# A change to a kernel

A Trainium2 kernel in Tile. Each change is traced through the code before it is run; then its result is given, and at the end why.

## The inputs

From the reference program:

~~~python
D_MODEL = 1024
BATCH = 1
SEQ = 1024
DEPTH = 1
GRID_W = 64
CTX_LEN = 256
D_SSM = D_MODEL // 2
SSM_GROUP_CH = 16
SSM_GROUPS = D_SSM // SSM_GROUP_CH
SSM_STATE = 64
D_POOL = D_MODEL // 2
POOL_WINDOWS = (2, 4, 8, 16)
POOL_GROUP_CH = D_POOL // len(POOL_WINDOWS)
FFN_HIDDEN = ((8 * D_MODEL // 3 + 255) // 256) * 256
RMS_EPS = 1e-6
DT_MIN = 1e-3
DT_MAX = 1e-1
kernel_name = "hybrid_s5_pool_prefix_dit_block"
_drawn_inputs = setup_inputs
def setup_inputs(seed: int = 0) -> dict:
    key = jax.random.key(seed)
    ks = jax.random.split(key, 28)
    f32 = jnp.float32
    def nrm(k, shape, scale):
        return jax.random.normal(k, shape, f32) * scale
    G, P, CH = SSM_GROUPS, SSM_STATE, SSM_GROUP_CH
    n_idx = jnp.arange(P, dtype=f32)
    return {
        "x": nrm(ks[0], (BATCH, SEQ, D_MODEL), 1.0),
        "c": nrm(ks[1], (BATCH, D_MODEL), 1.0),
        "ctx": nrm(ks[2], (BATCH, CTX_LEN, D_MODEL), 1.0),
        "c_ctx": nrm(ks[3], (D_MODEL,), 1.0),
        "w_mod": nrm(ks[4], (DEPTH, D_MODEL, 6 * D_MODEL), 0.5 * D_MODEL ** -0.5),
        "b_mod": nrm(ks[5], (DEPTH, 6 * D_MODEL), 0.01),
        "norm1_g": 1.0 + nrm(ks[6], (DEPTH, D_MODEL), 0.05),
        "norm2_g": 1.0 + nrm(ks[7], (DEPTH, D_MODEL), 0.05),
        "w_in": nrm(ks[8], (DEPTH, D_MODEL, D_SSM + D_POOL + 2 * D_MODEL), D_MODEL ** -0.5),
        "s5_a_re": -0.5 + nrm(ks[9], (DEPTH, 2, G, P), 0.01),
        "s5_a_im": math.pi * n_idx + nrm(ks[10], (DEPTH, 2, G, P), 0.01),
        "s5_log_dt": jax.random.uniform(ks[11], (DEPTH, 2, G), f32, math.log(DT_MIN), math.log(DT_MAX)),
        "s5_b_re": nrm(ks[12], (DEPTH, 2, G, P, CH), (2 * CH) ** -0.5),
        "s5_b_im": nrm(ks[13], (DEPTH, 2, G, P, CH), (2 * CH) ** -0.5),
        "s5_c_re": nrm(ks[14], (DEPTH, 2, G, CH, P), (2 * P) ** -0.5),
        "s5_c_im": nrm(ks[15], (DEPTH, 2, G, CH, P), (2 * P) ** -0.5),
        "s5_d": nrm(ks[16], (DEPTH, D_SSM), 0.5),
        "w_glu": nrm(ks[17], (DEPTH, D_SSM, D_SSM), D_SSM ** -0.5),
        "b_glu": nrm(ks[18], (DEPTH, D_SSM), 0.01),
        "pool_w": nrm(ks[19], (DEPTH, len(POOL_WINDOWS), POOL_GROUP_CH, POOL_GROUP_CH), POOL_GROUP_CH ** -0.5),
        "pool_scale": 1.0 + nrm(ks[20], (DEPTH, D_POOL), 0.1),
        "w_branch_a": nrm(ks[21], (DEPTH, D_SSM, D_MODEL), D_SSM ** -0.5),
        "w_branch_b": nrm(ks[22], (DEPTH, D_POOL, D_MODEL), D_POOL ** -0.5),
        "w_out": nrm(ks[23], (DEPTH, D_MODEL, D_MODEL), D_MODEL ** -0.5),
        "w_ffn_in": nrm(ks[24], (DEPTH, D_MODEL, 2 * FFN_HIDDEN), D_MODEL ** -0.5),
        "w_ffn_out": nrm(ks[25], (DEPTH, FFN_HIDDEN, D_MODEL), FFN_HIDDEN ** -0.5),
        "final_norm_g": 1.0 + nrm(ks[26], (D_MODEL,), 0.05),
    }
def setup_inputs(seed=0):
    import zlib
    import numpy as np
    out = dict(_drawn_inputs(seed))
    spreads = {}
    factors = {'ctx': 64.0,
     'c_ctx': 64.0,
     'b_mod': 5.765,
     'norm1_g': 6.41,
     'norm2_g': 3.575,
     's5_a_re': 64.0,
     's5_a_im': 64.0,
     's5_log_dt': 64.0,
     's5_b_re': 64.0,
     's5_b_im': 64.0,
     's5_c_re': 64.0,
     's5_c_im': 64.0,
     'w_glu': 8.0,
     'b_glu': 64.0,
     'pool_scale': 3.741}
    for name, (base, spread) in spreads.items():
        noise = np.random.default_rng([zlib.crc32(name.encode()), seed]).standard_normal(out[name].shape)
        drawn = base * np.exp(spread * noise) if base else spread * noise
        out[name] = __import__('jax').numpy.asarray(drawn.astype(out[name].dtype))
    for name, factor in factors.items():
        out[name] = (out[name] * factor).astype(out[name].dtype)
    return out
~~~

## The kernel

This version passes the check below. Parts that the changes do not touch are left out, as marked.

~~~python
import math
from collections import deque
from contextlib import ExitStack
import numpy as np
import concourse.bass as bass
import concourse.tile as tile
from concourse import mybir
from concourse.masks import make_identity
F32 = mybir.dt.float32
F32R = mybir.dt.float32r
I32 = mybir.dt.int32
AF = mybir.ActivationFunctionType
OP = mybir.AluOpType
D = 1024
# ... lines 15 to 19 left out
def half_pi_parts():
    parts, rest = [], math.pi / 2
    for _ in range(4):
# ... lines 23 to 34 left out
class Weights:
# ... lines 36 to 75 left out
    def take(self, ahead=1):
# ... lines 77 to 79 left out
        for _ in range(ahead - len(self.ready)):
            self.prep()
        return w
class Kernel:
# ... lines 84 to 90 left out
    def pool(self, name, side="left", bufs=1, space=None):
        kw = {"space": space} if space is not None else {"side": side, "reuse_waits": "tile"}
        return self.tc.tile_pool(name=name, bufs=bufs, **kw)
    def tmp(self):
        return self.const.tile([128, 512], F32, name="tmp", bufs=3)
    def raw(self):
        return self.wp.tile([128, 2048], F32, name="raw", bufs=2)
    def wt(self):
        return self.wp.tile([128, 1024], F32R, name="wt", bufs=5)
    def psum(self):
        return self.ps.tile([128, 512], F32, name="ps")
# ... lines 102 to 109 left out
    def rstd(self, pool, ss, n, tag, bufs=1):
        nc = self.nc
        new = lambda x: pool.tile([128, n], F32, name=tag + x, bufs=bufs)
        v, w, y, t = new("v"), new("w"), new("y"), new("t")
        nc.vector.tensor_scalar(v, ss, 1.0 / D, EPS, op0=OP.mult, op1=OP.add)
        nc.vector.tensor_scalar(w, ss, -0.5 / D, -0.5 * EPS, op0=OP.mult, op1=OP.add)
        nc.vector.tensor_scalar(y.bitcast(I32), v.bitcast(I32), -0.5, 1597463007.0,
                                op0=OP.mult, op1=OP.add)
        for _ in range(3):
# ... lines 119 to 125 left out
    def drain(self, n=None):
        while self.queue and (n is None or n > 0):
            self.queue.popleft()()
            if n is not None:
                n -= 1
    def run(self):
        tc, nc, es = self.tc, self.nc, self.es
        self.const = es.enter_context(self.pool("const"))
        self.wp = es.enter_context(self.pool("weights"))
        self.ps = es.enter_context(self.pool("ps", bufs=8, space=bass.MemoryType.PSUM))
        self.dram = es.enter_context(self.pool("scratch", space=bass.MemoryType.DRAM))
        es.enter_context(tc.manual_schedule())
# ... lines 138 to 148 left out
        hs, par, bpar = ExitStack(), ExitStack(), ExitStack()
        self.par = par.enter_context(self.pool("par", side="right"))
        self.bpar = bpar.enter_context(self.pool("bpar", side="right"))
        self.startup(hs)
        self.input_proj()
        bpar.close()
        vs = ExitStack()
        self.vp = vs.enter_context(self.pool("v"))
        self.sp = vs.enter_context(self.pool("span"))
# ... lines 158 to 162 left out
        self.section = {}
        eps = ExitStack()
        self.chunk_states(eps)
        for d in range(2):
            if f"W{d}" in self.dbg_outs:
                nc.sync.dma_start(self.dbg_outs[f"W{d}"][:, (1-d)*640:(9-d)*640], self.V[d][:, 1-d:9-d].rearrange("p a g b -> p (a g b)"))
        side = self.scan_steps()
        self.gate("b", 1, 2, side)
        self.flush_sections()
        eps.close()
        self.gate("b", 2, 8, side)
        with self.pool("fpool", side="right") as fp:
            loads = [self.f_loads(fp, m) for m in range(2)]
            self.gate("a", 0, 1, side)
            self.gate("a", 1, 2, side, 2)
            for _ in side:
                pass
            for d in range(2):
                if f"V{d}" in self.dbg_outs:
                    for i in range(9):
                        nc.sync.dma_start(self.dbg_outs[f"V{d}"][:, i * 512:i * 512 + 512].rearrange("p (g b) -> p g b", b=16), self.V[d][:, i, :, 0:16])
            for m in range(4):
                self.f_phase(fp, m, loads)
                if m == 1:
                    self.gate("a", 2, 3)
            if "yT" in self.dbg_outs:
                for m in range(4):
                    nc.sync.dma_start(self.dbg_outs["yT"][m * 128:m * 128 + 128], self.yT[m].rearrange("p t n -> p (t n)"))
        par.close()
        vs.close()
        self.ap1 = es.enter_context(self.pool("acts1", side="right"))
        self.bp = es.enter_context(self.pool("bpool", side="right"))
        self.late_gates()
        hs.close()
        self.ap2 = es.enter_context(self.pool("acts2"))
        self.rp = es.enter_context(self.pool("rowsp"))
        merged = self.branches()
        self.ffn(*self.out_proj(merged))
    def weight_order(self):
        W = self.W8 = Weights(self)
        cols = lambda w, c, n: w[:, c:c + n].rearrange("(k p) m -> p k m", p=128)
        two = [(0, 0), (0, 128)]
        w_in = self.w_in[0]
        W.units += W.job([cols(w_in, 896, 128)], 8, 128, [(0, 0)])
        for c in list(range(0, 512, 256)) + list(range(2048, 3072, 256)) + list(range(1024, 2048, 256)):
            W.units += W.job([cols(w_in, c, 256)], 8, 256, two)
            if c == 1280:
                W.units += W.job([self.pool_w[0].rearrange("j c m -> c j m")], 4, 128, [(0, 0)])
        W.units += W.job([cols(self.w_glu[0], 0, 512)], 4, 512, [(0, i * 128) for i in range(4)])
        for c in range(0, D, 256):
            W.units += W.job([cols(w[0], c, 256) for w in (self.w_branch_b, self.w_branch_a)], 4, 256,
                             [(s, i) for i in (0, 128) for s in (0, 1)])
        for b in range(NB):
            g = W.job([cols(self.w_ffn_in[0], b * 256, 256)], 8, 256, two)
            u = W.job([cols(self.w_ffn_in[0], FFN + b * 256, 256)], 8, 256, two)
            W.units += [g[0], u[0], g[1], u[1]]
    def load_small(self, sp, i):
        nc = self.nc
        srcs = (((self.c[0], 8), (self.c_ctx, 8)),
                ((self.b_mod[0], 48), (self.norm1_g[0], 8)),
                ((self.norm2_g[0], 8), (self.pool_scale[0], 4), (self.b_glu[0], 4)))[i]
        self.rows[i] = sp.tile([sum(n for _, n in srcs), 128], F32, name=f"rows{i}")
        at = 0
        for src, n in srcs:
            nc.sync.dma_start(self.rows[i][at:at + n, :], src.rearrange("(k p) -> k p", p=128))
            at += n
        if i == 2:
            self.drow = sp.tile([8, 4, 32], F32, name="drow")
            nc.vector.memset(self.drow, 0.0)
            nc.sync.dma_start(self.drow[:, :, 0:16], self.s5_d[0].rearrange("(u g c) -> u g c", g=4, c=16))
    def constants(self):
        nc, const = self.nc, self.const
        self.ident = const.tile([128, 128], F32, name="ident")
        make_identity(nc, self.ident)
        self.ones = const.tile([128, 128], F32, name="ones")
        nc.vector.memset(self.ones, 1.0)
        self.sgn = const.tile([128, 1], F32, name="sgn")
        nc.vector.memset(self.sgn[0:64], -1.0)
        nc.vector.memset(self.sgn[64:128], 1.0)
        self.nsgn = const.tile([128, 1], F32, name="nsgn")
# ... lines 243 to 252 stand in the diff
        nc, rows = self.nc, self.rows[i]
        n, at = rows.shape[0], (0, 16, 72)[i]
        p = self.psum()
        nc.tensor.transpose(p[:, :n], rows, self.ident[:n, :n])
        if i == 0:
            nc.scalar.activation(self.cols[:, :n], p[:, :n], AF.Silu)
        else:
            nc.vector.tensor_copy(self.cols[:, at:at + n], p[:, :n])
        if i == 1:
            nc.vector.tensor_scalar(self.cols[:, 24:32], self.cols[:, 24:32], 1.0, None, op0=OP.add)
        if i == 2:
# ... lines 264 to 271 stand in the diff
        nc.gpsimd.iota(pos, pattern=[[1, 64]], base=0, channel_multiplier=0,
                       allow_small_or_imprecise_dtypes=True)
        self.inv = const.tile([128, 4, 64], F32, name="inv")
        lo = sp.tile([128, 64], F32, name="plo")
        for j, w in enumerate(WINDOWS):
            o = self.inv[:, j]
            nc.vector.tensor_scalar(lo, pos, float(-(w // 2)), 0.0, op0=OP.add, op1=OP.max)
            nc.vector.tensor_scalar(o, pos, float(w // 2), 64.0, op0=OP.add, op1=OP.min)
            nc.vector.tensor_tensor(o, o, lo, op=OP.subtract)
            nc.vector.reciprocal(o, o)
    def modulate(self, p, w, m, z, dst):
        nc = self.nc
        tmp = self.tmp()
        nc.scalar.activation(tmp[:, :w], p[:, :w], AF.Identity, scale=m[:, 2 + z:3 + z], bias=m[:, z:z + 1])
        nc.vector.tensor_copy(dst[0], tmp[:, :w])
# ... lines 287 to 311 stand in the diff
            nc.sync.dma_start(w, self.w_in[0, k * 128:k * 128 + 128, 512:896])
            slab_raw[k] = w
        def split_slab(k):
            t = self.wt()
            hi, lo = t[:, 0:384], t[:, 384:768]
            nc.scalar.activation(hi, slab_raw[k], AF.Copy)
            (nc.vector if k < 4 else nc.gpsimd).tensor_tensor(lo, slab_raw[k], hi.bitcast(F32), op=OP.subtract)
# ... lines 319 to 326 stand in the diff
                nc.vector.tensor_scalar(x3[:, t0 + i], x3[:, t0 + i], r[:, i:i + 1], None, op0=OP.mult)
# ... lines 328 to 347 stand in the diff
                nc.vector.tensor_scalar(m[:, 2:4], p[:, o + 2:o + 4], self.cols[:, 24 + kt:25 + kt],
                                        self.cols[:, 64 + kt:65 + kt], op0=OP.add, op1=OP.mult)
        def trans(kt, hh):
            p = self.psum()
            for i in range(4):
                nc.tensor.transpose(p[:, i * 128:i * 128 + 128], x3[:, 4 * hh + i, kt * 128:kt * 128 + 128], self.ident)
            dst = [a[:, kt, hh * 512:hh * 512 + 512] for a in self.h]
            self.modulate(p, 512, self.mods[:, kt], 0, dst)
        def mm(kt, q):
            wh, wl = slabs[kt]
            a = tuple(x[:, kt, q * 512:q * 512 + 512] for x in self.h)
# ... lines 359 to 468 stand in the diff
        self.s5_trans_b("c", 1)
        self.W8.load()
        for n in ("Pr", "Pi"):
            self.dbg(n, getattr(self, n).rearrange("p a b -> p (a b)"))
        self.W8.prep()
        st.close()
        self.mm_ub = mm
    def load_ctx(self):
        nc = self.nc
        self.xc = self.raw().rearrange("p (t d) -> p t d", t=2)
        for t in range(8):
            src = bass.AP(tensor=self.ctx.tensor, offset=self.ctx.offset + t * D,
                          ap=[[8 * D, 8], [64 * D, 4], [1, D]])
            nc.sync.dma_start(self.xc[(t % 4) * 32:(t % 4) * 32 + 32, t // 4], src)
    def scale_ctx(self, sp):
        nc = self.nc
        ss = sp.tile([128, 2, 2], F32, name="css")
        for t in range(2):
            for q in range(2):
                nc.scalar.activation(self.tmp(), self.xc[:, t, q * 512:q * 512 + 512], AF.Square,
                                     accum_out=ss[:, q, t:t + 1])
        nc.vector.tensor_tensor(ss[:, 0], ss[:, 0], ss[:, 1], op=OP.add)
        r = self.rstd(sp, ss[:, 0], 2, "rc")
        for t in range(2):
            nc.vector.tensor_scalar(self.xc[:, t], self.xc[:, t], r[:, t:t + 1], None, op0=OP.mult)
    def input_proj(self):
        nc = self.nc
        st = ExitStack()
        sp = st.enter_context(self.pool("inproj", side="right"))
        new_ut = lambda: sp.tile([128, 8, 160], F32, name="ut")
        ut = new_ut()
        hc = [sp.tile([128, 8, 256], F32R, name=f"hc{i}") for i in range(2)]
        pools = [self.pool_diff(sp, j) for j in range(4)]
        def begin(j, ps):
            next(pools[j])
            pools[j].send(ps)
        def chain(*gens):
            for g in gens:
                yield from g
        mats = chain(self.build_e(sp), self.build_f(sp))
        def pool_steps():
            for j in range(4):
                next(pools[j])
                yield
                if 1 <= j <= 2:
                    begin(j + 1, self.ub[j + 1])
                yield from pools[j]
        pooling = pool_steps()
        for q in range(2):
            self.mm_ub(6, q)
        for kt in range(8):
            if kt == 2:
                self.mm_ub(7, 0)
            if kt == 5:
                self.mm_ub(7, 1)
                begin(0, self.ub[0])
                begin(1, self.ub[1])
            p = self.psum()
            for t in range(2):
                nc.tensor.transpose(p[:, t * 128:t * 128 + 128], self.xc[:, t, kt * 128:kt * 128 + 128], self.ident)
            self.modulate(p, 256, self.mods[:, kt], 1, [b[:, kt] for b in hc])
            if kt >= 5:
                next(pooling, None)
        self.W8.load()
        def side():
            i = 0
            while True:
                next(mats, None)
                if i % 2:
                    next(pooling, None)
                i += 1
                yield
        side = side()
        self.ub.append(self.proj(None, side))
        for m in range(4):
            ps = self.proj(hc, side)
            ut = ut if m == 0 else new_ut()
            for q in range(2):
                nc.scalar.activation(ut[:, 4 - 4 * q:8 - 4 * q, 0:128][:, ::-1],
                                     ps[q].rearrange("p (t n) -> p t n", t=4), AF.Copy)
            nc.scalar.activation(ut[:, :, 128:160][:, ::-1], ps[2][:, :256].rearrange("p (t n) -> p t n", t=8), AF.Copy)
            nc.scalar.dma_start(self.uT[m], ut)
        for g in (mats, pooling):
            for _ in g:
                pass
        st.close()
    def proj(self, hc=None, side=None, ahead=1):
        wh, wl = self.W8.take(ahead)
        ps = [self.psum() for _ in range(3 if hc else 2)]
# ... lines 558 to 566 left out
    def pool_diff(self, ep, j):
# ... lines 568 to 571 left out
        up = ep.tile([128, 80, 16], F32, name="up", bufs=2)
# ... lines 573 to 579 left out
        while True:
            a, b = (1, 0) if width == 2 else (width // 4, width // 4)
            s = ep.tile([128, 80, 16], F32, name="s", bufs=3)
# ... lines 583 to 592 left out
        dn = ep.tile([128, 80, 16], F32, name="s", bufs=3)[:, 0:64].rearrange("p (t i) b -> p t i b", t=8)
# ... lines 594 to 606 left out
    def s5_trans_a(self):
        nc, par = self.nc, self.bpar
        p = self.psum()
        for i in range(3):
            nc.tensor.transpose(p[:, i * 64:i * 64 + 64], self.nat[:, i].rearrange("q s p -> q (s p)"),
                                self.ident[:64, :64])
# ... lines 613 to 629 left out
    def s5_trans_b(self, kind, hf):
        nc = self.nc
        own, exc = (self.own_exc[kind][:, i, :, hf * 8:hf * 8 + 8] for i in range(2))
        p = self.psum()
        for c in range(8):
            nc.tensor.transpose(p[:, c * 64:c * 64 + 64], self.nats[kind][hf * 8 + c], self.ident[:64, :64])
        v = p.rearrange("p (c q) -> p q c", c=8)
        if kind == "c":
            nc.scalar.activation(own, v, AF.Copy, scale=self.nsgn)
        else:
            nc.scalar.activation(own, v, AF.Copy)
        nc.scalar.activation(exc[0:64], v[64:128], AF.Copy)
        nc.scalar.activation(exc[64:128], v[0:64], AF.Copy)
# ... lines 643 to 653 left out
    def s5_discretize_a(self):
        N = 64
        par = self.bpar
# ... lines 657 to 789 left out
    def build_e(self, sp):
        nc = self.nc
        sh = [128, 4, 16, 8]
        before = None
        for i in range(17):
# ... lines 795 to 806 left out
            if before:
                e, dst = before
                p = self.psum()
                for g in range(4):
                    nc.tensor.transpose(p[:, g * 128:g * 128 + 128], e[:, g].rearrange("p c t -> p (c t)"), self.ident)
                et = sp.tile([128, 512], F32, name="out", bufs=2)
# ... lines 813 to 817 left out
    def ef_tiles(self, sp):
        return sp.tile([128, 576], F32, name="ef", bufs=4), sp.tile([128, 576], F32, name="eft", bufs=2)
    def build_f(self, sp):
        nc = self.nc
        sh = [128, 4, 9, 16]
        before, ends = None, None
        kb = {}
        bb = self.own_exc["b"].rearrange("p a q c -> p (a q c)")
        def end(u, p):
# ... lines 827 to 829 left out
            nc.vector.scalar_tensor_tensor(o, self.eyes, self.dcol[:, u:u + 1], o, op0=OP.mult, op1=OP.add)
            src = bass.AP(tensor=b.tensor, offset=b.offset, ap=[b.ap[0], [16, 8], [1, 128]])
            nc.sync.dma_start(self.Md[u // 2][:, :, u % 2], src)
        for i in range(18):
            u, d = i // 2, 1 - i % 2
            if i < 16:
                if d == 1:
                    kb[u] = sp.tile([128, 240], F32, name="kb", bufs=2)
# ... lines 838 to 850 left out
            if before:
# ... lines 852 to 855 left out
                p = self.psum()
                for g in range(4):
                    at = (bd * 32 + bu * 4 + g) * 16
                    nc.tensor.matmul(p[32 * g:32 * g + 32, 0:128], bb[:, at:at + 32],
                                     f[:, g, bd:bd + 8].rearrange("p s c -> p (s c)"),
                                     start=True, stop=True, skip_group_check=True)
# ... lines 862 to 868 left out
    def chunk_states(self, es):
        nc, vp = self.nc, self.vp
        self.V = V = [vp.tile([128, 9, 32, 20], F32, name=f"V{d}") for d in range(2)]
        ep = es.enter_context(self.pool("epool", side="right"))
        U, ET = {}, {}
        def load_u(m, q=nc.sync):
            U[m] = ep.tile([128, 8, 160], F32, name="U", bufs=3)
            q.dma_start(U[m], self.uT[m].rearrange("(g c) t n -> (c t) g n", g=8))
        def load_e(m, d, q=nc.sync):
            ET[m, d] = ep.tile([128, 8, 128], F32, name="ET", bufs=4)
# ... lines 879 to 885 left out
        sections = self.mod_sections((2,), self.work.rearrange("p a n -> p (a n)"),
                                     ep.tile([128, 2, 512], F32, name="eacc"))
        self.s5_powers()
        self.gate("b", 0, 1)
        for m in range(4):
            for d in range(2):
                for g0, n in ((0, 3), (3, 3), (6, 2)):
                    p = self.psum()
                    for i in range(n):
                        nc.tensor.matmul(p[:, i * 160:i * 160 + 160], ET[m, d][:, g0 + i], U[m][:, g0 + i],
                                         start=True, stop=True, skip_group_check=True)
# ... lines 897 to 907 left out
    def scan_steps(self):
        nc, sp, V = self.nc, self.sp, self.V
# ... lines 910 to 937 left out
        X = work[:, 0:4].rearrange("p (z i) (s q) -> p z (i s) q", z=2, q=64)
        tot = [V[0][:, 8], V[1][:, 0]]
        for lo, first, n in ((16, 0, 4), (0, 4, 15)):
            for d in range(2):
                src = tot[d][:, :, lo:lo + n] if d == 0 or n == 4 else tot[d][:, :, 1:16]
                x = X[:, 0, first:first + n, d * 32:d * 32 + 32].rearrange("p b g -> p g b")
                C.tensor_copy(x if d == 0 else x[:, :, ::-1], src)
            A.activation(X[0:64, 1, first:first + n], X[64:128, 0, first:first + n], AF.Copy)
            A.activation(X[64:128, 1, first:first + n], X[0:64, 0, first:first + n], AF.Copy)
# ... lines 947 to 949 left out
        for k in range(18):
            C.tensor_tensor(b, X[:, ::-1, k], self.AI[:, ::-8], op=OP.mult)
            C.tensor_tensor(a, X[:, :, k], ar, op=OP.mult)
            C.tensor_tensor(X[:, :, k + 1], X[:, :, k + 1], b, op=OP.add)
            C.tensor_tensor(X[:, :, k + 1], X[:, :, k + 1], a, op=OP.add)
# ... lines 955 to 957 left out
        for d in range(2):
            x, xs = (X[:, z, 3:19, d * 32:d * 32 + 32].rearrange("p b g -> p g b") for z in range(2))
# ... lines 960 to 974 left out
    def f_loads(self, fp, m):
        nc = self.nc
        Fw = fp.tile([128, 2, 8, 128], F32, name="Fw", bufs=2)
        nc.sync.dma_start(Fw, self.Fd[m])
        M = fp.tile([128, 4, 2, 128], F32, name="M", bufs=2)
        nc.sync.dma_start(M, self.Md[m].rearrange("(g c) t u n -> c t g u n", g=4)[0:16].rearrange(
            "c t g u n -> (c t) g (u n)").rearrange("p g (u n) -> p g u n", u=2))
        U = fp.tile([128, 8, 128], F32, name="U2", bufs=2)
        nc.sync.dma_start(U, self.uT[m].rearrange("(g c) t n -> (c t) g n", g=8)[:, :, 0:128])
        return Fw, M, U
    def f_phase(self, fp, m, loads):
# ... lines 986 to 988 left out
        for hf in range(2):
            p = self.psum()
            for i in range(4):
                g = hf * 4 + i
                o = p[:, i * 128:i * 128 + 128]
                nc.tensor.matmul(o, M[:, i, hf], U[:, g], start=True, stop=False, skip_group_check=True)
                for d in range(2):
                    nc.tensor.matmul(o, Fw[:, d, g], self.V[d][:, d:d + 8, m * 8 + g, 0:16],
                                     start=False, stop=(d == 1), skip_group_check=True)
# ... lines 998 to 1002 left out
    def at1(self, dt=F32R):
        return self.ap1.tile([128, 512], dt, name="a1", bufs=36)
    def at2(self, dt=F32R):
        return self.ap2.tile([128, 512], dt, name="a2", bufs=32)
    def ld(self, src=None):
        t = self.bp.tile([128, 512], F32, name="ld", bufs=7)
# ... lines 1009 to 1019 left out
    def mod_sections(self, todo, work=None, sums=None):
# ... lines 1021 to 1023 left out
        def load(i):
            if i < n:
                h, k = divmod(i, 8)
                c = todo[h // 2] * D + h % 2 * 512
                w[i] = self.ld() if work is None else work[:, i % 6 * 512:i % 6 * 512 + 512]
                nc.sync.dma_start(w[i], self.w_mod[0, k * 128:k * 128 + 128, c:c + 512])
        def finish(h):
            s, q = todo[h // 2], h % 2
            if q == 0:
                self.section[s] = self.const.tile([128, 8], F32, name=f"cols{s}")
            cols = self.section[s]
            p, a = self.psum(), acc.pop(h)[0]
            for j in range(4):
                nc.tensor.matmul(p[:, j:j + 1], a[:, j * 128:j * 128 + 128], self.ones[:, 0:1],
                                 start=(j == 0), stop=True, skip_group_check=True)
            b = 16 + s * 8 + q * 4
            nc.vector.tensor_tensor(cols[:, 4 * q:4 * q + 4], p[:, :4], self.cols[:, b:b + 4], op=OP.add)
            if q == 1 and s in (2, 5):
                nc.sync.dma_start(self.gd[s // 3].rearrange("(k p) -> p k", p=128), cols)
            if q == 1 and s == 4:
                nc.vector.tensor_scalar(cols, cols, 1.0, None, op0=OP.add)
                nc.vector.tensor_tensor(cols, cols, self.cols[:, 72:80], op=OP.mult)
        def flush(age=0):
            for h in [h for h, (_, i) in acc.items() if i is not None and at[0] - i >= age]:
                finish(h)
        self.flush_sections = flush
        def steps():
            for i in range(ahead):
                load(i)
            for i in range(n):
                at[0] = i
                h, k = divmod(i, 8)
                c = self.cols[:, k:k + 1]
# ... lines 1057 to 1067 left out
    def row(self, src, name):
        row = self.rp.tile([128, 1024], F32, name=name)
        self.nc.sync.dma_start(row, bass.AP(tensor=src.tensor, offset=src.offset, ap=[[0, 128], [1, D]]))
        return row
    def late_gates(self):
# ... lines 1073 to 1075 left out
        def tiles():
# ... lines 1077 to 1082 left out
            for i, (kind, j, q, _) in enumerate(srcs):
# ... lines 1084 to 1088 left out
        def pool_mm(j):
            ps = [self.psum() for _ in range(2)]
            self.mm3(ps, ph[:, j], pl[:, j], ds.pop(j), True, True)
            row = []
            for q in range(2):
                t = self.tmp()
                nc.vector.tensor_scalar(t, ps[q], self.cols[:, 80 + j:81 + j], None, op0=OP.mult)
# ... lines 1096 to 1114 left out
    def branch(self, acts, left, side=None):
        wh, wl = self.W8.take(min(2, left))
        ps = [self.psum() for _ in range(2)]
# ... lines 1118 to 1122 left out
    def branches(self):
        nc = self.nc
        ya = []
        for m in range(4):
# ... lines 1127 to 1130 left out
            for q in range(2):
                t, u = self.ld(), self.ld()
                nc.scalar.activation(t, ps[q], AF.Sigmoid, bias=self.cols[:, 84 + m:85 + m])
# ... lines 1134 to 1163 left out
    def out_proj(self, merged):
        nc, W = self.nc, self.W
        def mm(p, k, t, q):
            s = slice((t % 4) * 128, (t % 4) * 128 + 128)
            mh, ml = (a[:, s] for a in merged[k][t // 4])
            wh, wl = W[k, q]
            nc.tensor.matmul(p, mh, wh, start=(k == 0), stop=False)
            nc.tensor.matmul(p, mh, wl, start=False, stop=False)
            nc.tensor.matmul(p, ml, wh, start=False, stop=(k == 7))
        x1 = [[None, None] for _ in range(8)]
        xl = {}
        def load_x(t, q):
            src = bass.AP(tensor=self.x.tensor, offset=self.x.offset + t * D + q * 512,
                          ap=[[8 * D, 8], [64 * D, 16], [1, 512]])
            xl[t, q] = self.ld(src)
# ... lines 1179 to 1181 left out
        ps = [self.psum() for _ in range(8)]
        for k in range(8):
# ... lines 1184 to 1186 left out
            if k >= 6:
                load_x(2 * k - 12, 0)
                load_x(2 * k - 11, 0)
            for t in range(8):
                mm(ps[t], k, t, 0)
                if k == 7:
                    if t + 4 < 8:
                        load_x(t + 4, 0)
                    evac(ps[t], t, 0)
        h2 = [[None, None] for _ in range(8)]
# ... lines 1197 to 1200 left out
        def scale(t):
            xs[t] = [self.at1(F32) for _ in range(2)]
            for q in range(2):
                nc.vector.tensor_scalar(xs[t][q], x1[t][q], rs[t], None, op0=OP.mult)
        def trans(hh):
            for kt in range(8):
                p = self.psum()
                for i in range(4):
                    nc.tensor.transpose(p[:, i * 128:i * 128 + 128],
                                        xs[hh * 4 + i][kt // 4][:, (kt % 4) * 128:(kt % 4) * 128 + 128], self.ident)
                tm = self.ld()
                if kt % 2:
                    nc.vector.tensor_scalar(tm, p, sc2[:, kt:kt + 1], sh2[:, kt:kt + 1], op0=OP.mult, op1=OP.add)
                else:
                    nc.scalar.activation(tm, p, AF.Identity, scale=sc2[:, kt:kt + 1], bias=sh2[:, kt:kt + 1])
                h2[kt][hh] = self.split_a(tm, self.at2 if kt < 4 else self.at1, None, nc.vector if kt % 2 else None)
                yield
        load_x(0, 1)
        load_x(1, 1)
        self.W8.prep()
        self.W8.prep()
        steps = trans(0)
        for t in range(8):
            p = self.psum()
            for k in range(8):
                mm(p, k, t, 1)
                if t == 6 and k in (0, 2, 4, 6, 7) or t == 5 and k in (3, 5, 7):
                    next(steps)
            if t + 2 < 8:
                load_x(t + 2, 1)
# ... lines 1231 to 1242 left out
        return x1, h2, trans(1)
    def row_rstd(self, xt, tag):
        nc, bp = self.nc, self.bp
        ss = bp.tile([128, 2], F32, name=tag + "ss", bufs=2)
        for q in range(2):
            nc.scalar.activation(self.tmp(), xt[q], AF.Square, accum_out=ss[:, q:q + 1])
        s1 = bp.tile([128, 1], F32, name=tag + "s1", bufs=2)
        nc.vector.tensor_tensor(s1, ss[:, 0:1], ss[:, 1:2], op=OP.add)
        return self.rstd(bp, s1, 1, tag, 6)
    def ffn(self, x1, h2, trans1):
# ... lines 1253 to 1263 left out
        def mms(ps, w, qs, side=None):
            for k in range(8):
                self.mm3([ps[q] for q in qs], w[0][:, k], w[1][:, k], [h2[k][q] for q in qs], k == 0, k == 7)
                for _ in range((0, 1, 1, 1, 1, 2, 2, 0)[k] if side else 0):
                    next(side, None)
        def evac(m, pg, pu, qs):
            ts = [self.tmp() for _ in qs]
# ... lines 1271 to 1276 left out
        def part_a(m, sides=()):
# ... lines 1278 to 1280 left out
            pg = [self.psum() for _ in range(2)]
# ... lines 1282 to 1288 left out
            pu = [self.psum() for _ in range(2)]
# ... lines 1290 to 1295 left out
        def part_a_halves(m, between, side=None):
            wg = self.W8.take()
            wu = self.W8.take(0)
            for q in range(2):
                pg, pu = {q: self.psum()}, {q: self.psum()}
# ... lines 1301 to 1305 left out
                if q == 0:
                    between()
# ... lines 1308 to 1313 left out
        def part_b(ms, done=None):
            for t in range(8):
                for q in range(2):
                    p = self.psum()
# ... lines 1318 to 1323 left out
        def between():
            for _ in range(8):
                next(sections, None)
        def rest():
            for _ in sections:
# ... lines 1329 to 1332 left out
        part_a_halves(0, between, trans1)
# ... lines 1334 to 1345 left out
    def finish(self, xt, t):
        nc = self.nc
        r = self.row_rstd(xt, "f")
        for q in range(2):
            o = self.ld()
            nc.vector.scalar_tensor_tensor(o, xt[q], r, self.fin[:, q * 512:q * 512 + 512], op0=OP.mult, op1=OP.mult)
            dst = bass.AP(tensor=self.out.tensor, offset=self.out.offset + t * D + q * 512,
                          ap=[[8 * D, 8], [64 * D, 16], [1, 512]])
            nc.sync.dma_start(dst, o)
_INS = ["x", "c", "ctx", "c_ctx", "w_mod", "b_mod", "norm1_g", "norm2_g", "w_in", "s5_a_re", "s5_a_im",
# ... lines 1356 to 1358 left out
def kernel(**inputs):
# ... lines 1360 to 1372 left out
    with _tile.TileContext(nc, schedule_with_timeline_sim=True) as tc:
        with ExitStack() as es:
# ... lines 1375 to 1377 left out
~~~

## The check

Each version is built for the chip and then run in the instruction-level simulator with its race detector on. The run must end, and the outputs must be finite and agree with the reference within bounds. A version can fail by a data race, a semaphore race, a deadlock, NaN or inf, wrong values, a read of memory that it has not written, or a refusal by the build. The simulator fills memory that was never written with NaN and refuses most reads of bytes that still belong to an earlier tile. Tile gives a tile its slot at its first write; tiles of one tag take their slots in the order in which the code first writes them, while other ready work may be reordered; a deadlock over slots is found when the kernel is built. The race detector takes semaphore waits and drains, with what follows from them, as order. Queue order serves between TensorE's matmuls and transposes, except in the row-tile case below; on another engine it does not order a compute instruction's write after an earlier compute instruction's read, whatever the distance. It also counts as data races, when nothing orders them, two engines on one PSUM bank and 32-partition quadrant, reads included; two matmuls from different row tiles of one tiling mode into one bank and quadrant; and two Pool instructions in which different Q7 cores both read or both write the same 16 partitions, the cores being counted from each operand's start partition. A wait on an engine's compute instruction covers its earlier compute instructions. Most reads of SBUF or PSUM bytes last written under another tensor's name are refused, padding included.

## Change 1, to the kernel above

~~~diff
--- before.py
+++ after.py
@@ -243,10 +243,13 @@
         nc.vector.memset(self.nsgn[0:64], 1.0)
         nc.vector.memset(self.nsgn[64:128], -1.0)
         self.cols = const.tile([128, 88], F32, name="cols")
-    def warm_up(self):
+        self.eyes = self.bpar.tile([128, 16], F32, name="eyes")
+        nc.vector.reduce_sum(self.eyes, self.ident.rearrange("p (j c) -> p c j", c=32)[:, 0:16],
+                             axis=mybir.AxisListType.X)
+    def warm_up(self, n):
         nc = self.nc
         p = self.psum()
-        for i in range(12):
+        for i in range(n):
             nc.tensor.matmul(p[:, :128], self.ident, self.ident, start=True, stop=True)
         nc.scalar.activation(self.cols[:, 0:1], self.sgn, AF.Silu)
     def columns(self, i):
@@ -264,8 +267,6 @@
             nc.tensor.transpose(p[:, 96:104], self.drow.rearrange("u g c -> u (g c)"), self.ident[:8, :8])
             self.dcol = self.bpar.tile([128, 8], F32, name="dcol")
             nc.vector.tensor_copy(self.dcol, p[:, 96:104])
-            self.eyes = self.bpar.tile([128, 16], F32, name="eyes")
-            nc.vector.reduce_sum(self.eyes, self.ident.rearrange("p (g c) -> p c g", c=32)[:, 0:16], axis=mybir.AxisListType.X)
     def window_sizes(self, sp):
         nc, const = self.nc, self.const
         pos = sp.tile([128, 64], F32, name="pos")
@@ -287,25 +288,22 @@
         nc.gpsimd.tensor_tensor(dst[1], tmp[:, :w], dst[0].bitcast(F32), op=OP.subtract)
     def startup(self, hs):
         nc = self.nc
-        st, early = ExitStack(), ExitStack()
+        st = ExitStack()
         sp = st.enter_context(self.pool("startup", side="right"))
-        ep = early.enter_context(self.pool("early"))
+        self.hp = hs.enter_context(self.pool("h"))
+        self.h = [self.hp.tile([128, 8, 1024], F32R, name=f"h{i}") for i in range(2)]
         x3 = sp.tile([128, 8, 1024], F32, name="x3")
         def load_x(t):
             src = bass.AP(tensor=self.x.tensor, offset=self.x.offset + t * D,
                           ap=[[8 * D, 8], [64 * D, 16], [1, D]])
             nc.sync.dma_start(x3[:, t], src)
         wm = {}
-        def load_mod_part(kp, s, k0=0, n=8):
-            if k0 == 0:
-                wm[kp, s] = (ep.tile([128, 8, 256], F32, name=f"wm{kp}{s}") if kp < 2 else
-                             sp.tile([128, 8, 256], F32, name="wm", bufs=2))
-            c = s * D + kp * 256
-            nc.sync.dma_start(wm[kp, s][:, k0:k0 + n], self.w_mod[0, k0 * 128:(k0 + n) * 128, c:c + 256].rearrange(
-                "(k p) m -> p k m", p=128))
-        def load_mod(kp):
+        def load_mod(kp, i):
+            wm[kp, i] = sp.tile([128, 4, 2, 256], F32, name="wm", bufs=3)
             for s in range(2):
-                load_mod_part(kp, s)
+                c = s * D + kp * 256
+                nc.sync.dma_start(wm[kp, i][:, :, s], self.w_mod[0, i * 512:i * 512 + 512, c:c + 256].rearrange(
+                    "(k p) m -> p k m", p=128))
         slabs, slab_raw = {}, {}
         def load_slab(k):
             w = sp.tile([128, 384], F32, name="slab", bufs=3)
@@ -319,8 +317,7 @@
             slabs[k] = (hi, lo)
         ss = sp.tile([128, 8], F32, name="ss")
         def squares(t):
-            junk = sp.tile([128, 1024], F32, name="junk")
-            nc.scalar.activation(junk, x3[:, t], AF.Square, accum_out=ss[:, t:t + 1])
+            nc.scalar.activation(self.h[1][:, 7], x3[:, t], AF.Square, accum_out=ss[:, t:t + 1])
         def scales(t0, n):
             r = self.rstd(sp, ss[:, t0:t0 + n], n, f"r{t0}")
             for i in range(n):
@@ -328,20 +325,22 @@
         self.mods = self.bpar.tile([128, 8, 4], F32, name="mods")
         rows = {}
         def mod_rows(kp):
-            rows[kp] = sp.tile([2, 2, 256], F32, name="mrow", bufs=2)
+            rows[kp] = sp.tile([128, 512], F32, name="mrow")
             p = self.psum()
-            for s in range(2):
-                for k in range(8):
-                    nc.tensor.matmul(p[:2, s * 256:s * 256 + 256], self.cols[:, k:k + 9:8], wm[kp, s][:, k],
-                                     start=(k == 0 and s == 0), stop=(k == 7), skip_group_check=True)
-            nc.vector.tensor_copy(rows[kp].rearrange("z s m -> z (s m)"), p[:2])
+            for i in range(2):
+                for j in range(4):
+                    nc.tensor.matmul(p[32 * j:32 * j + 32], ccols[:, i * 4 + j],
+                                     wm[kp, i][:, j].rearrange("p s m -> p (s m)"),
+                                     start=(i == 0), stop=(i == 1), skip_group_check=True)
+            nc.vector.tensor_copy(rows[kp], p)
         def mod_cols(kts):
             p = self.psum()
             for kt in kts:
                 for s in range(2):
                     c = (kt % 2) * 128
-                    nc.tensor.transpose(p[:, (kt % 2) * 4 + 2 * s:(kt % 2) * 4 + 2 * s + 2],
-                                        rows[kt // 2][:, s, c:c + 128], self.ident[:2, :2])
+                    nc.tensor.matmul(p[:, (kt % 2) * 4 + 2 * s:(kt % 2) * 4 + 2 * s + 2],
+                                     rows[kt // 2][:, s * 256 + c:s * 256 + c + 128], self.eyes[:, 0:2],
+                                     start=True, stop=True, skip_group_check=True)
             for kt in kts:
                 m, o = self.mods[:, kt], (kt % 2) * 4
                 nc.vector.tensor_scalar(m[:, 0:2], p[:, o:o + 2], self.cols[:, 16 + kt:17 + kt], None, op0=OP.add)
@@ -359,110 +358,111 @@
             for j in range(3):
                 c = slice(j * 128, j * 128 + 128)
                 self.mm3([self.ub[j][q]], wh[:, c], wl[:, c], [a], kt == 0, kt == 7)
+        def slab(k):
+            split_slab(k)
+            if k + 3 < 8:
+                load_slab(k + 3)
         self.rows = {}
         self.load_small(sp, 0)
-        load_mod_part(0, 0, 0, 4)
-        load_mod_part(0, 0, 4, 4)
-        load_mod_part(0, 1)
+        for t in range(4):
+            load_x(t)
+        load_mod(0, 0)
+        self.load_small(sp, 1)
+        load_mod(0, 1)
+        load_slab(0)
         self.constants()
-        self.warm_up()
+        self.warm_up(12)
         self.window_sizes(sp)
         self.s5_load_a(sp)
         self.columns(0)
-        load_mod_part(1, 0)
-        self.load_small(sp, 1)
-        load_mod_part(1, 1)
-        load_mod(2)
-        for t in range(4):
-            load_x(t)
-        load_slab(0)
-        load_slab(1)
+        ccols = sp.tile([128, 8, 32], F32, name="ccols")
+        nc.gpsimd.memset(ccols, 0.0)
+        nc.vector.tensor_copy(ccols[:, :, 0:2], self.cols[:, 0:16].rearrange("p (z k) -> p k z", z=2))
         for t in range(4, 8):
             load_x(t)
-        load_slab(2)
-        mod_rows(0)
+        load_mod(1, 0)
+        load_slab(1)
         self.s5_trans_a()
         self.s5_discretize_a()
-        self.drain(24)
-        mod_rows(1)
-        self.columns(1)
-        mod_cols((0, 1))
-        self.drain(10)
         for t in range(4):
             squares(t)
-        mod_cols((2, 3))
+        self.drain(20)
         scales(0, 2)
-        mod_rows(2)
         scales(2, 2)
-        early.close()
-        self.hp = hs.enter_context(self.pool("h"))
-        self.h = [self.hp.tile([128, 8, 1024], F32R, name=f"h{i}") for i in range(2)]
-        load_mod(3)
-        self.load_small(sp, 2)
+        self.columns(1)
+        self.drain(10)
+        mod_rows(0)
+        load_mod(1, 1)
         self.s5_load_b()
         self.s5_load_c()
+        load_slab(2)
         split_slab(0)
-        split_slab(1)
-        for t in range(4, 7):
+        trans(0, 0)
+        mod_cols((0, 1))
+        load_mod(2, 0)
+        self.load_small(sp, 2)
+        for t in range(4, 8):
             squares(t)
-        trans(0, 0)
         trans(1, 0)
-        squares(7)
-        scales(4, 4)
+        self.ub = [[self.psum() for _ in range(2)] for _ in range(3)]
+        mm(0, 0)
+        scales(4, 2)
+        slab(1)
+        scales(6, 2)
+        mm(1, 0)
+        trans(0, 1)
+        trans(1, 1)
+        self.drain(6)
+        mm(0, 1)
+        mod_rows(1)
+        load_mod(2, 1)
+        load_slab(3)
+        load_mod(3, 0)
+        self.load_ctx()
+        mm(1, 1)
         trans(2, 0)
-        mod_cols((4, 5))
-        self.ub = [[self.psum() for _ in range(2)] for _ in range(3)]
-        def slab(k):
-            split_slab(k)
-            if k + 1 < 8:
-                load_slab(k + 1)
-        mm(0, 0)
+        mod_cols((2, 3))
         slab(2)
         trans(3, 0)
-        self.drain(6)
-        mm(1, 0)
+        self.drain(12)
+        mm(2, 0)
         slab(3)
-        trans(0, 1)
-        self.drain(6)
-        mm(2, 0)
-        trans(1, 1)
-        self.drain(6)
+        trans(2, 1)
+        self.drain(12)
         mm(3, 0)
-        trans(2, 1)
-        slab(4)
-        self.drain(6)
-        mm(0, 1)
         trans(3, 1)
         self.s5_trans_b("b", 0)
         self.drain(14)
-        mm(1, 1)
+        mm(2, 1)
+        mod_rows(2)
+        load_mod(3, 1)
+        self.s5_trans_b("b", 1)
+        self.drain(14)
+        mm(3, 1)
+        mod_cols((4, 5))
         trans(4, 0)
-        self.s5_trans_b("b", 1)
-        self.load_ctx()
+        slab(4)
+        trans(5, 0)
         self.drain(14)
-        mm(2, 1)
+        mm(4, 0)
         trans(4, 1)
         slab(5)
+        self.columns(2)
         self.drain(14)
-        mm(3, 1)
-        trans(5, 0)
+        mm(5, 0)
+        trans(5, 1)
         slab(6)
-        self.drain(14)
         mod_rows(3)
-        mm(4, 0)
-        self.columns(2)
+        mm(4, 1)
         mod_cols((6, 7))
-        trans(5, 1)
-        mm(4, 1)
         self.scale_ctx(sp)
         self.drain()
         trans(6, 0)
         trans(6, 1)
         slab(7)
-        mm(5, 0)
+        mm(5, 1)
         self.s5_bbar()
         self.drain()
-        mm(5, 1)
         trans(7, 0)
         trans(7, 1)
         self.s5_trans_b("c", 0)
~~~

### Trace

1. The diff in order.
- `constants`: `eyes` `[128,16]` moves here from `columns(2)`, still in `bpar`, reduced from `ident`.
- `warm_up(n)`: the count becomes a parameter, called with 12.
- `startup`: the `early` pool goes; `hp` and `h[0..1]` open at the start, on the left.
- `load_mod(kp, i)`: `wm` becomes `[128,4,2,256]` with 3 slots and holds half of K.
- `squares`: the junk output goes to `h[1][:, 7]`.
- `mod_rows`: four column tiles in one bank, `mrow` `[128,512]` with one slot.
- `mod_cols`: matmuls against `eyes[:, 0:2]` replace the transposes.
- `slab(k)`: loads `k+3` instead of `k+1`.
- Main sequence: new `ccols`, and loads, `columns`, `mod_rows`, `mod_cols`, `trans`, `mm`, `drain` and `load_ctx` reordered.

2. `eyes`. `ident.rearrange("p (j c) -> p c j", c=32)[:, 0:16]` summed over j gives `eyes[p,c] = 1` where `p % 32 == c`. `make_identity` precedes it in `constants`. The tile lies in `bpar`, which is closed after `input_proj`, so the read in `build_f` is still served. This closes.

3. `mod_rows` for kp=0. For i=0, j=0..3, `ccols[:, j]` is `[128,32]` and `wm[0,0][:, j]` flattens to `[128,512]`; the output is `p[32j:32j+32]`, 512 fp32, one bank. For i=1 the K-tiles are 4..7 with `start=False, stop=True`. Does the `start` of j=1 clear the bits of j=0? The Trainium skill's PSUM page says `first_mm` clears bits for the bank on the 32-partition quadrants written, so each j owns its quadrant. All four use K=128 from partition 0, so they are not different row tiles. All 128 partitions of p are written before the copy. Columns 2..31 of `ccols` are zero from the memset, and columns 0:2 hold c and c_ctx through `"p (z k) -> p k z"`. Tile orders the Pool memset before the Vector copy, since both name the same tile.

4. `mod_cols` arithmetic. Output `[128,2]` is `sum_p rows[p, m] * eyes[p, z]`, which is rows z, 32+z, 64+z and 96+z added: the four K partials. The column offset `s*256 + c` matches the `(s m)` order. Each matmul starts and stops its own columns, so clearing the bank's bits loses no sum. The values are right.

5. Slots of `wm`, three. First writes run (0,0),(0,1),(1,0),(1,1),(2,0),(2,1),(3,0),(3,1). `load_mod(1,1)` and `load_mod(2,0)` follow `mod_rows(0)`; (2,1) and (3,0) follow `mod_rows(1)`; (3,1) follows `mod_rows(2)`. Each slot has its last reader earlier in program order. `mrow` with one slot: `mod_rows(1)` follows `mod_cols((0,1))`, `mod_rows(2)` follows `mod_cols((2,3))`, `mod_rows(3)` follows `mod_cols((4,5))`. No cycle in either tag.

6. Slots of `slab`, three. Loads run 0,1,2,4,3,5,6,7, since `slab(1)` loads 4 and 3 is loaded by hand later. Load 4 follows the split of 0, load 3 that of 1, load 5 that of 2, load 6 that of 3. When 6 is loaded, 4 and 5 are live and the slot of 3 is free, so a free slot always exists. `wt` holds at most three slabs in this stretch.

7. `squares` into `h[1][:, 7]`: 1024 fp32 wide, equal to `x3[:, t]`. The K-tile 7 region is rewritten by `trans(7, 0)` and `trans(7, 1)` before `mm(7, …)` in `input_proj`. Tile tracks the overlap under the same tile name. The junk is never consumed.

8. Does each `trans(kt, hh)` find its inputs? `trans(0, 0)` needs x3 blocks 0..3 scaled: `scales(0, 2)` and `scales(2, 2)` precede. `trans(0, 1)` follows `scales(4, 2)` and `scales(6, 2)`. It also calls `self.modulate(p, 512, self.mods[:, kt], 0, dst)`, which runs `activation(..., scale=m[:, 2 + z:3 + z], bias=m[:, z:z + 1])`, so it reads `mods[:, 0, 2]` and `mods[:, 0, 0]`. Who writes them? In the printed code only `mod_cols`, by `m[:, 0:2]` and `m[:, 2:4]`.

9. The order around that read in the new sequence is:
`mod_rows(0)`, `load_mod(1, 1)`, `self.s5_load_b()`, `self.s5_load_c()`, `load_slab(2)`, `split_slab(0)`, `trans(0, 0)`, `mod_cols((0, 1))`.
`trans` is an ordinary function, not a generator and not queued, so its two-operand read of `mods[:, 0]` is issued before any `mod_cols` call. `mods` is created by `self.bpar.tile([128, 8, 4], …)` without a memset. In the old order `mod_cols((0, 1))` and `mod_cols((2, 3))` both stood before `trans(0, 0)`.

10. Can Tile mend the order? Its dependencies follow the traced order: a read before the write becomes a write-after-read, holding `mod_cols` behind `trans`. Scheduling is manual besides. So the first ACTIVATE of `modulate` takes scale and bias from bytes of `mods` that nothing has written, on every schedule; the simulator fills those with NaN. Nothing rewrites `h[:][:, 0, 0:512]` before `mm(0, 0)`, so the error would also reach the first projection.

11. The other pairs: kt=1 runs after `mod_cols((0, 1))`; kt=2,3 after `mod_cols((2, 3))`; kt=4,5 after `mod_cols((4, 5))`; kt=6,7 after `mod_cols((6, 7))`. `mod_cols((0, 1))` reads `cols[:, 16:18]`, `24:26` and `64:66`, filled by `columns(1)` earlier. Only kt=0, hh=0 is out of order.

12. `load_ctx` takes a `raw` slot (two) earlier than before, now ahead of `s5_trans_b("b", 0)`. Whether `nats` lives in `raw` depends on lines left out, so nothing rests on it. Right-side growth is about +8 (`wm`) −4 (`junk`) −2 (`mrow`) +1 (`ccols`) = 3 KiB; the total cannot be formed.

13. Weighing: the read of `mods[:, 0]` in `trans(0, 0)` before its only writer is certain on every schedule and comes early in the kernel. The `raw` slot question is only possible. The expected first failure is a read of unwritten memory, with NaN as its consequence if it were let through.

Verdict before the run: it reads memory that it has not written, or goes out of bounds (chance of passing: 3 in 100).

### Result

The version read memory that it had not written, or went out of bounds.

~~~text
RuntimeError: Attempt to read data for sbuf tensor mods_129 (id: 10) accessed memory that's uninitialized
~~~

## Trying a fix

Steps 8 to 10 found this fault: the `mods_129` of the message is the `mods` tile there, read by `trans(0, 0)`. A repair must issue `mod_cols((0, 1))` first; its inputs, `mod_rows(0)` and `columns(1)`, already stand earlier. Step 11 leaves no other pair to mend.

~~~diff
--- before.py
+++ after.py
@@ -398,6 +398,6 @@
         load_slab(2)
         split_slab(0)
+        mod_cols((0, 1))
         trans(0, 0)
-        mod_cols((0, 1))
         load_mod(2, 0)
         self.load_small(sp, 2)
~~~

With the swap, both writes to `mods[:, 0]` precede the ACTIVATE that takes them as scale and bias, and Tile can order the read after them. No tile or space is added; two PSUM tiles only change places before `ub` takes six of the eight slots. The message came from a read during the run, so the build had found no slot deadlock, the `load_ctx` one included. A later fault hidden behind this read remains the main risk. Chance of passing: 84 in 100.

The patched version read memory that it had not written, or went out of bounds.

~~~text
RuntimeError: Attempt to read data for sbuf tensor mods_129 (id: 10) accessed memory that's uninitialized
~~~

### A second try, on top of the first

The run shows that the first patch fell short: its cause was right for K-tile 0, but a second read of the same tile stood behind it. Its claim that no other pair needed mending was wrong, as is step 11 for K-tile 2. After `mm(1, 1)` the code runs `trans(2, 0)` and only then `mod_cols((2, 3))`. The call passes `self.mods[:, 2]` to `modulate`, whose ACTIVATE reads columns 2 and 0 as scale and bias, while up to there only `mod_cols((0, 1))` has written `mods`. That order comes from the change's new sequence. A repair has to issue `mod_cols((2, 3))` first; its inputs, `mod_rows(1)` and `columns(1)`, stand earlier. For K-tiles 1 and 3 to 7, the printed order has the writer before the first `trans`.

~~~diff
--- before.py
+++ after.py
@@ -421,6 +421,6 @@
         self.load_ctx()
         mm(1, 1)
+        mod_cols((2, 3))
         trans(2, 0)
-        mod_cols((2, 3))
         slab(2)
         trans(3, 0)
~~~

With this swap each of the four `mod_cols` calls precedes every `trans` of its two K-tiles, so no read of `mods` meets unwritten bytes. The single `mrow` slot still frees before `mod_rows(2)`. While up to six `ub` tiles are held, `mod_cols` and `trans` share the rest of the eight PSUM slots in turn, as before. Every printed `mm` also follows its `trans` and `slab`. What lies later in the kernel has not yet run with these values. Chance of passing: 88 in 100.

The patched version passed the check.

The pass, in the simulator and not on a chip, confirms that both swaps together suffice; no run had the second swap alone, so the code carries the need for the first. The patch cures the fault by issuing the writer first. It gives up the change's issue of four transposes ahead of `mod_cols` at K-tiles 0 and 2. By the printed code, `mod_cols((0, 1))` could also stand right after `mod_rows(0)`.

## Why change 1 failed

The rule comes from the check's text: a version can fail by a read of memory that it has not written, and such a read of `mods` is refused here. Tile keeps the traced order of a read and a later write, so the writer has to be issued first. The same rule decides both out-of-order calls. The kernel before the change kept the same `modulate` lines safe by issuing `mod_cols((0, 1))` and `mod_cols((2, 3))` before `trans(0, 0)`.

A chip would be harmed (not run): by the code, scale and bias would be leftover bytes, and `mm(0, 0)` consumes the result.

The trace in hindsight. The forecast was right. Steps 8 to 10 decided it.

Step 11 is false at "kt=2,3 after `mod_cols((2, 3))`" and "Only kt=0, hh=0 is out of order": the diff prints `trans(2, 0)` first, so kt=2, hh=0 is a second such read, while kt=3 is in order. The first try relied on that step and failed for it.

Step 12 leaves `nats` to left-out lines. The pass of the patched version, which keeps the slots, loads and `mod_rows` unchanged, agrees with the conclusions of steps 3 to 7 and settles the doubts of step 12 for the simulator. One phrase of step 3 is wrong without touching its argument: columns 0:2 of `ccols` hold the SiLU of c and c_ctx, since `columns(0)` fills `cols` through `AF.Silu`. The NaN consequence in step 13 was not run.

To carry over. When calls are reordered by hand, check that each call that reads a tile still comes after the calls that write the bytes it reads, here every `trans(kt, 0)` against the `mod_cols` that holds its kt, and do not stop at the first one found out of order.
